# A change to a kernel

A Trainium2 kernel in Tile. Each change is traced through the code before it is run; then its result is given, and at the end why.

## The inputs

From the reference program:

~~~python
D_MODEL = 1024
BATCH = 1
SEQ = 2048
DEPTH = 1
DEC_BATCH = 8
DEC_SEQ = 16
PAST_LEN = 1024
CHUNK = 64
MIX_WIDTH = D_MODEL
RET_WIDTH = MIX_WIDTH // 2
RET_HEADS = 4
RET_HEAD_DIM = RET_WIDTH // RET_HEADS
SSM_WIDTH = MIX_WIDTH - RET_WIDTH
SSM_GROUP = 16
SSM_GROUPS = SSM_WIDTH // SSM_GROUP
SSM_STATE = 64
IN_WIDTH = 4 * RET_WIDTH + 2 * SSM_WIDTH
ROPE_BASE = 10000.0
EPS = 1e-6
DT_MIN = 1e-3
DT_MAX = 1e-1
LAMBDA_RE_MAX = -1e-4
kernel_name = "retnet_s5_parallel_heads_stream_step"
_first_inputs = setup_inputs
_narrow_inputs = setup_inputs
~~~

The reference program's inputs, by name, type and shape:

~~~text
x_prompt: float32 [1, 2048, 1024]
x_sample: float32 [8, 16, 1024]
state_ret: float32 [1, 8, 4, 128, 128]
state_ssm_re: float32 [1, 8, 32, 64]
state_ssm_im: float32 [1, 8, 32, 64]
norm_g: float32 [1, 1024]
w_in: float32 [1, 1024, 3072]
ret_norm_g: float32 [1, 4, 128]
ssm_lambda_re: float32 [1, 32, 64]
ssm_lambda_im: float32 [1, 32, 64]
ssm_log_step: float32 [1, 32]
ssm_b_re: float32 [1, 32, 64, 16]
ssm_b_im: float32 [1, 32, 64, 16]
ssm_c_re: float32 [1, 32, 16, 64]
ssm_c_im: float32 [1, 32, 16, 64]
ssm_d: float32 [1, 512]
w_glu: float32 [1, 512, 512]
b_glu: float32 [1, 512]
w_out: float32 [1, 1024, 1024]
final_norm_g: float32 [1024]
~~~

## The kernel

This version passes the check below. Parts that the changes do not touch are left out, as marked.

~~~python
import math
from contextlib import ExitStack
import numpy as np
import concourse.bass as bass
import concourse.tile as tile
from concourse import mybir
from concourse._compat import with_exitstack
# ... lines 8 to 13 stand in the diff
PSUM = bass.MemoryType.PSUM
DRAM = bass.MemoryType.DRAM
D = 1024
NK = 8
NH = 4
# ... lines 19 to 24 stand in the diff
    m, l = np.arange(128)[:, None], np.arange(128)[None, :]
    c[:, 0:128] = m <= l
    c[:, 128:256] = (m <= l) & (m // 16 == l // 16)
    t = np.arange(128)
    i = t % 16
    even = (t // 16) % 2 == 0
    for h in range(NH):
        sc = 128.0 ** -0.5
        c[:, 256 + h] = GAM[h] ** (127 - t) * sc
        c[:, 260 + h] = GAM[h] ** (15 - i) * sc
        c[:, 264 + h] = GAM[h] ** (15 - i) * sc * even
# ... lines 36 to 43 left out
    half = 64
    inv = (10000.0 ** (-np.arange(half) / half)).astype(np.float32)
    pos = np.concatenate([np.arange(2048), np.tile(1024 + np.arange(16), 8)]).astype(np.float32)
    ang = (pos[:, None] * inv[None, :]).astype(np.float32).astype(np.float64)
    rot = np.concatenate([np.cos(ang), np.sin(ang)], axis=1)
    return np.eye(128, dtype=np.float32), c.astype(np.float32), rot.astype(np.float32)
@with_exitstack
def kernel_body(ctx: ExitStack, tc: tile.TileContext, eye, cst, rot, x_prompt, x_sample, state_ret,
# ... lines 52 to 55 left out
    dma = nc.sync.dma_start
    act = nc.scalar.activation
    V = nc.vector
    G = nc.gpsimd
    mm = nc.tensor.matmul
    tr = nc.tensor.transpose
    def dap(t, off, ap):
        return bass.AP(tensor=t.tensor, offset=t.offset + off, ap=ap)
    def pool(name, bufs=1, st=ctx, **kw):
        return st.enter_context(tc.tile_pool(name=name, bufs=bufs, **kw))
    def right(name, st):
        return pool(name, st=st, side="right", reuse_waits="tile")
# ... lines 68 to 75 stand in the diff
    ud = dr.tile([512, 8, NCOL], F32, name="ud")
    gd = dr.tile([512, 8, NCOL], F32, name="gd")
    yd = dr.tile([512, 8, 280], F32, name="yd")
    od = dr.tile([17, 128, NH, 128], F32, name="od")
    td = dr.tile([32, 128, 128], F32, name="td")
    wd = dr.tile([16, 128, 4, 128], F32, name="wd")
# ... lines 82 to 101 stand in the diff
    def orow(t):
        src = y_prompt if t < 16 else y_sample
        return dap(src, (t * 128 * D) if t < 16 else 0, [[D, 128], [1, D]])
    def rsqrt_col(out, ss, eb, tmp):
# ... lines 106 to 124 stand in the diff
            p = pbank(bank, "hnps")
# ... lines 126 to 141 stand in the diff
            dma(o, self.src)
# ... lines 143 to 168 stand in the diff
        def __init__(self):
            self.off, self.named = 0, {}
        def __call__(self, name, shape, bufs=1, share=None):
            if name not in self.named:
                n = int(np.prod(shape[1:]))
                if share is None:
# ... lines 175 to 181 left out
            o = q[0] + (q[3] % q[2]) * q[1]
            q[3] += 1
            v = zf[:shape[0], o:o + q[1]]
            if len(shape) > 2:
# ... lines 186 to 223 stand in the diff
    def warm_up(n):
        for _ in range(n):
            mm(pw[:, 0:128], warm, warm, start=True, stop=True)
    warm_up(13)
    def idle(n):
        for _ in range(n):
            yield 1
    def s5_setup():
        n16 = [128, 16]
        L3 = sa("L3", [16, 3, 128])
# ... lines 234 to 242 left out
        for r, src in ((0, b_re), (1, b_im)):
            dma(Bm[:, r], dap(src, 0, [[16, 128], [2048, 16], [1, 16]]))
        for r, src in ((0, c_re), (1, c_im)):
# ... lines 246 to 252 left out
        pt = pbank("sc", "lamps")
# ... lines 254 to 265 left out
        pt = pbank("o", "hps")
# ... lines 267 to 271 left out
        pt = pbank("sc", "cps")
# ... lines 273 to 277 left out
        WS = sa("WS", [128, 6, 192], share="ws")
        def exp_(out, x, n):
            M = 12582912.0 + 127.0
            t0, t1, t2, t3 = (WS[:, i, 0:n] for i in range(4))
# ... lines 282 to 300 left out
        TH = sa("TH", [128, 12, 16])
# ... lines 302 to 310 left out
        CS = sa("CS", [128, 2, 12, 16])
        M0 = 12582912.0
        th = TH.rearrange("p a b -> p (a b)")
        cs, sn = (CS[:, i].rearrange("p a b -> p (a b)") for i in range(2))
        t0, t1, t2, t3, kf, m = (WS[:, i, :] for i in range(6))
        cq, sq = kf, m
# ... lines 317 to 332 left out
        V.scalar_tensor_tensor(t1, t1, 1.0, th, op0=OP.add, op1=OP.mult)
# ... lines 334 to 348 left out
        t0, t1, t2 = z(), z(), z()
# ... lines 350 to 403 left out
        for b4 in range(8):
# ... lines 405 to 408 left out
            for q in range(2):
                g = g0 + q
                cb = [Ct[:, r, g, None, :].to_broadcast([128, 9, 16]) for r in range(2)]
# ... lines 412 to 449 left out
            src = ka[:, 112:240]
# ... lines 451 to 461 left out
        for E, nmax, i0 in ((EB, 32, 3), (EA, 8, 8)):
# ... lines 463 to 465 left out
            while n <= nmax:
# ... lines 467 to 469 left out
                if 1 < n < nmax:
                    sh = [128, 16, n - 1]
                    ub = [CS[:, r, i, :, None].to_broadcast(sh) for r in range(2)]
                    yield from cmul(E[:, :, 0, n + 1:2 * n], E[:, :, 1, n + 1:2 * n], E[:, :, 0, 1:n], E[:, :, 1, 1:n], ub[0], ub[1], sh)
# ... lines 474 to 476 left out
    p = pbank("st", "smps")
    tr(p[:, 0:8], smalls[0:8, 0, :], ident[:8, :8])
    tr(p[:, 8:12], smalls[0:4, 1, :], ident[:4, :4])
    tr(p[:, 12:16], smalls[0:4, 2, :], ident[:4, :4])
    DT = sa("DT", [64, 8])
# ... lines 482 to 498 stand in the diff
    pend_store = []
# ... lines 500 to 507 stand in the diff
        if ci == 0 and not gate:
            nm = ("ct", "tw", "wt", "ws")[cb]
            off = sa.named[nm][0]
# ... lines 511 to 545 stand in the diff
            mm(self.pj, hl, w[:, 0, :], start=False, stop=k == NK - 1)
# ... lines 547 to 571 stand in the diff
                tr(p[:, q * 128:(q + 1) * 128], self.rot[:, q].rearrange("p a d -> p (a d)"), ident)
            self.qkT = tp.tile([128, 2, 128], F32, name="qkT", bufs=2)
            act(self.qkT, p[:, 0:256].rearrange("p (q n) -> p q n", q=2), AF.Copy)
        def r2(self):
            p = pbank("sc", "scps")
            mm(p[:, 0:128], self.qkT[:, 1, :], self.qkT[:, 0, :], start=True, stop=True)
            self.sm = tp.tile([128, 128], F32, tag="sm", name="sm", bufs=1)
# ... lines 579 to 581 left out
        def stats(self, o):
            h_ = self.h
            s = tp.tile([128, 4], F32, name="ss", bufs=2)
# ... lines 585 to 589 left out
        def r3(self):
            h_, t = self.h, self.t
# ... lines 592 to 606 left out
        def r3s_load(self):
            self.Sb = tp.tile([128, 8, 128], F32, tag="Sb", name="Sb", bufs=1)
            dma(self.Sb, dap(state_ret, self.h * 16384, [[128, 128], [65536, 8], [1, 128]]))
        def r3s(self):
            h_ = self.h
            Sb = self.Sb
# ... lines 613 to 619 left out
        def state(self, q):
            Sb = self.Sb
# ... lines 622 to 634 left out
        def r4(self):
            p = pbank("tr", "onps")
            tr(p[:, 0:128], self.on, ident)
            onT = tp.tile([128, 128], F32, name="onT", bufs=2)
            act(onT, p[:, 0:128], AF.Copy, scale=rgT[:, self.h:self.h + 1])
            self.onT = onT
        def st(self):
            dma(dap(od, self.t * 65536 + self.h * 128, [[512, 128], [1, 128]]), self.onT)
    stream, hooks = [], {}
# ... lines 644 to 704 stand in the diff
        hook(n + 13, s.r1)
        hook(n + 15, s.r2)
        if s.t < 16:
            hook(n + 21, s.r3)
            hook(n + 26, s.r4)
            hook(n + 30, s.st)
        else:
            hook(n, s.r3s_load)
            hook(n + 17, s.r3s)
            hook(n + 23, s.r3s2)
            for q in range(4):
# ... lines 716 to 729 stand in the diff
        hook(i, hns[t].stat)
# ... lines 731 to 749 stand in the diff
    class S5:
        def __init__(self, g):
            self.g = g
        def load_v(self):
            g = self.g
            x = xp.tile([128, D], F32, tag="x", name="uraw", bufs=2)
            self.ur = x[:, 0:2 * NCOL].rearrange("p (e n) -> p e n", e=2)
            self.vr = x[:, 2 * NCOL:2 * NCOL + 256].rearrange("p (e n) -> p e n", e=2)
            dma(self.vr, dap(wd, g * 65536, [[512, 128], [128, 2], [1, 128]]))
            for e in range(2):
                dma(self.ur[:, e, :], dap(ud, (2 * g + e) * 16 * 8 * NCOL, [[NCOL, 8], [8 * NCOL, 16], [1, NCOL]]))
        def load_y(self):
# ... lines 762 to 767 left out
        def split_u(self, l):
            if l == 0:
                self.U = s5("U5", [128, 2, 2, NCOL], F32R, 2)
                act(self.U[:, 0], self.ur, AF.Copy)
            else:
                V.tensor_tensor(self.U[:, 1], self.ur, self.U[:, 0].bitcast(F32), OP.subtract)
        def split_v(self, l):
            if l == 0:
                self.wv = s5("wv", [128, 2, 2, 128], F32R)
                act(self.wv[:, 0], self.vr, AF.Copy)
            else:
                V.tensor_tensor(self.wv[:, 1], self.vr, self.wv[:, 0].bitcast(F32), OP.subtract)
        def split_c(self, l):
            if l == 0:
                self.wc = s5("wc", [128, 2, 4, 128], F32R)
                act(self.wc[:, 0], self.cr, AF.Copy)
            else:
                V.tensor_tensor(self.wc[:, 1], self.cr, self.wc[:, 0].bitcast(F32), OP.subtract)
        def split_h(self, l):
            H, g = self.H, self.g
            if l == 0:
                self.hl = s5("hl", [128, 2, 2, NCOL], F32R)
                act(self.hl[:, 0], H, AF.Copy)
                G.tensor_copy(finp[:, :, g:g + 1], H[:, :, 256:257])
                for e in range(2):
                    G.tensor_copy(fins[:, e, :, g:g + 1], H[:, e, 259:281:3, None])
            else:
                V.tensor_tensor(self.hl[:, 1], H, self.hl[:, 0].bitcast(F32), OP.subtract)
        def tables(self, i):
# ... lines 797 to 800 left out
            E = self.E
# ... lines 802 to 805 left out
            ev = [E[:, r, 0:256].rearrange("p (a b) -> p a b", a=8) for r in range(2)]
# ... lines 807 to 832 left out
        def rot1(self, i):
            E = self.E
            if i == 0:
                self.t4 = [s5(f"q{j}", [128, NCOL]) for j in range(4)]
            v, e = ((0, 0), (1, 1), (1, 0), (0, 1))[i]
            V.tensor_tensor(self.t4[i][:, 1:], self.Vs[:, v, :], E[:, e, 1:], OP.mult)
        def rot2(self, i):
            t4 = self.t4
            if i == 0:
                self.Dv = s5("dh", [128, 2, NCOL])
                V.memset(self.Dv[:, :, 0:1], 0.0)
            Dv = self.Dv
            G.tensor_tensor(Dv[:, i, 1:], t4[2 * i][:, 1:], t4[2 * i + 1][:, 1:], OP.subtract if i else OP.add)
            G.tensor_copy(Dv[:, i, 257:280:3], h0[:, i, self.g::16])
        def scan(self, i):
            if i == 0:
                self.Gs = s5("Vs", [128, 2, NCOL])
            V.tensor_tensor_scan(self.Gs[:, i, :], self.Rm, self.Dv[:, i, :], 0.0, OP.mult, OP.add)
        def unrot(self, i):
            E, Gs = self.E, self.Gs
            if i == 0:
                self.t4 = [s5(f"q{j}", [128, NCOL]) for j in range(4)]
            t4 = self.t4
            V.tensor_tensor(t4[2 * i], Gs[:, 0, :], E[:, i, :], OP.mult)
            G.tensor_tensor(t4[2 * i + 1], Gs[:, 1, :], E[:, 1 - i, :], OP.mult)
        def states(self, i):
            t4 = self.t4
            if i == 0:
                self.H = s5("dh", [128, 2, NCOL])
            e, r = i // 2, i % 2
            q = slice(e * 64, (e + 1) * 64)
            V.tensor_tensor(self.H[r * 64:r * 64 + 64, e, :], t4[2 * r][q], t4[2 * r + 1][q], OP.add if r else OP.subtract)
# ... lines 865 to 873 left out
            self.ys = ubp.tile([128, 560], F32, tag="ub", name="ysb", bufs=2).rearrange("p (e n) -> p e n", e=2)
            for e in range(2):
                act(self.ys[:, e, :], self.py[e][:, 0:280], AF.Copy)
        def gelu1(self):
            self.gw = s5("gw", [128, 2, 280])
            act(self.gw, self.ys, AF.Square, scale=0.044715 ** 0.5)
        def gelu2(self):
            V.scalar_tensor_tensor(self.gw, self.gw, 1.0, self.ys, op0=OP.add, op1=OP.mult)
        def gelu3(self):
            act(self.gw, self.gw, AF.Tanh, scale=0.7978845608028654)
        def gelu4(self):
            V.scalar_tensor_tensor(self.ys, self.gw, 1.0, self.ys, op0=OP.add, op1=OP.mult)
        def store(self):
            for e in range(2):
# ... lines 888 to 1033 stand in the diff
                    sh = dict(t=8)
                    mv = m[:, 4 + cb, :, :].rearrange("p l (j t) -> p l j t", t=8)
                    act(mv[:, 0], z, AF.Copy)
                    V.tensor_tensor(mv[:, 1], z, mv[:, 0].bitcast(F32), OP.subtract)
                else:
                    mv = m[:, 4 + cb, :, :].rearrange("p l (b h t) -> p l b h t", h=2, t=8)
                    for hf in range(2):
                        z = zbuf[0][:, cb, :, 257 + hf:257 + hf + 22:3].rearrange("p t b -> p b t")
# ... lines 1042 to 1048 stand in the diff
            for k in range(NK):
                w = wo[hf][k].t
                mm(p, m[:, k, 0, :], w[:, 0, cw], start=k == 0, stop=False)
                mm(p, m[:, k, 0, :], w[:, 1, cw], start=False, stop=False)
                mm(p, m[:, k, 1, :], w[:, 0, cw], start=False, stop=k == NK - 1)
            if lo == 0:
                self.s = zp.tile([128, 8], F32, name="fs", bufs=2)
                self.r = zp.tile([128, D], F32, name="res", bufs=2)
            V.tensor_tensor(self.x[:, c], p, self.x[:, c], OP.add)
            act(self.r[:, c], self.x[:, c], AF.Square, scale=1.0 / 32.0, accum_out=self.s[:, i:i + 1])
# ... lines 1059 to 1064 left out
        def last(self):
# ... lines 1066 to 1078 left out
            act(self.r[:, 0:512], x[:, 0:512], AF.Copy, scale=s[:, 5:6])
            nc.scalar.dma_start(dap(y_sample, 0, [[D, 128], [1, 512]]), self.r[:, 0:512])
        def store(self):
            dma(orow(self.t), self.r)
    outs = [Out(t) for t in range(17)]
    hook(G0 + 44, outs[0].load)
    hook(G0 + 46, outs[1].load)
    hook(G0 + 58, outs[0].split_o)
    dma(C, cst)
    for t in range(8):
# ... lines 1089 to 1117 stand in the diff
        if t + 1 < 17:
            outs[t + 1].split()
        if t == 16:
            outs[15].store()
            outs[16].last()
# ... lines 1123 to 1125 left out
        if t > 0:
            outs[t - 1].store()
# ... lines 1128 to 1136 left out
def kernel(**inputs):
# ... lines 1138 to 1143 left out
    eye, cst, rot = host_constants()
    arrays, args = {}, []
    for name, a in [("eye", eye), ("cst", cst), ("rot", rot)] + [(n, inputs[n]) for n in _INS]:
        a = _np.ascontiguousarray(a)
        arrays[f"in_{name}_dram"] = a
        args.append(nc.dram_tensor(f"in_{name}_dram", a.shape, _mybir.dt.from_np(a.dtype), kind="ExternalInput").ap())
    for i, shape in enumerate(_OUTS):
        args.append(nc.dram_tensor(f"out_{i}_dram", shape, _mybir.dt.float32, kind="ExternalOutput").ap())
# ... lines 1152 to 1155 left out
~~~

## The check

Each version is built for the chip and then run in the instruction-level simulator with its race detector on. The run must end, and the outputs must be finite and agree with the reference within bounds. A version can fail by a data race, a semaphore race, a deadlock, NaN or inf, wrong values, a read of memory that it has not written, or a refusal by the build. The simulator fills memory that was never written with NaN and refuses most reads of bytes that still belong to an earlier tile. Tile gives a tile its slot at its first write; tiles of one tag take their slots in the order in which the code first writes them, while other ready work may be reordered; a deadlock over slots is found when the kernel is built.

## Change 1, to the kernel above

~~~diff
--- before.py
+++ after.py
@@ -8,6 +8,7 @@
 F32 = mybir.dt.float32
 F32R = mybir.dt.float32r
 BF16 = mybir.dt.bfloat16
+F16 = mybir.dt.float16
 I32 = mybir.dt.int32
 AF = mybir.ActivationFunctionType
 OP = mybir.AluOpType
@@ -19,6 +20,7 @@
 EPS = 1e-6
 NCOL = 281
 CW = 128 * 2 + 24 + NCOL + 16
+HS = 1024.0
 GAM = [1.0 - 2.0 ** (-5.0 - h) for h in range(NH)]
 def host_constants():
     c = np.zeros((128, CW), np.float64)
@@ -68,8 +70,6 @@
     dr = pool("dr", space=DRAM)
     ps = pool("ps", space=PSUM)
     per = pool("per")
-    stM = ctx.enter_context(ExitStack())
-    mid = right("mid", stM)
     ctx.enter_context(tc.manual_schedule())
     def pbank(tag, name):
         return ps.tile([128, 512], F32, tag=tag, name=name, bufs=2 if tag in ("pj", "aux") else 1)
@@ -82,20 +82,20 @@
     C = per.tile([128, CW], F32, name="C")
     ident = per.tile([128, 128], F32, name="ident")
     cmask, smask = C[:, 0:128], C[:, 128:256]
-    vsp, vss, vse, vso = (C[:, 256 + 4 * i:260 + 4 * i] for i in range(4))
     ebp, ebs = C[:, 272:276], C[:, 276:280]
     scanm = C[:, 280:280 + NCOL]
     diag16 = C[:64, 280 + NCOL:]
-    half_ = per.tile([128, 2], F32, name="half_")
+    half_ = per.tile([128, 3], F32, name="half_")
     epsc = half_[:, 0:1]
     nhalf = half_[:, 1:2]
+    epsh = half_[:, 2:3]
     V.memset(epsc, EPS)
     V.memset(nhalf, -0.5)
-    R1 = per.tile([128, 9, NK, 2, 128], F32R, name="R1")
-    rots = mid.tile([128, 9, 128], F32, name="rots")
+    V.memset(epsh, EPS / HS ** 2)
     gcol = per.tile([128, 20], F32, name="gcol")
+    ones = per.tile([128, 128], F32, name="ones")
+    V.memset(ones, 1.0)
     ngT, rgT, bgT, fdT = gcol[:, 0:8], gcol[:, 8:12], gcol[:, 12:16], gcol[:, 16:20]
-    EB = mid.tile([128, 16, 2, 32], F32, name="EB")
     def xrow(t):
         src = x_prompt if t < 16 else x_sample
         return dap(src, (t * 128 * D) if t < 16 else 0, [[D, 128], [1, D]])
@@ -106,19 +106,17 @@
         G.tensor_tensor(tmp, ss, eb, OP.add)
         G.tensor_tensor(out, tmp, nhalf, OP.pow)
     class Hn:
-        def __init__(self, t, slot, pl):
-            self.t, self.slot, self.pl = t, slot, pl
+        def __init__(self, t):
+            self.t = t
         def load(self, buf=None):
-            self.x = self.pl.tile([128, D], F32, tag="x", name="xt", bufs=2) if buf is None else buf()
+            self.x = xp.tile([128, D], F32, tag="x", name="xt", bufs=2) if buf is None else buf()
             dma(self.x, xrow(self.t))
-        def angles(self):
-            dma(rots[:, self.slot, :], dap(rot, self.t * 128 * 128, [[128, 128], [1, 128]]))
         def stat(self):
-            s = self.pl.tile([128, 4], F32, tag="xs", name="xs", bufs=3)
+            s = xp.tile([128, 4], F32, tag="xs", name="xs", bufs=3)
             self.s = s
-            j = R1[:, self.slot, 0:4, :, :].rearrange("p k l n -> p (k l n)")
-            act(j, self.x, AF.Square, scale=1.0 / 32.0, accum_out=s[:, 0:1])
-            rsqrt_col(s[:, 2:3], s[:, 0:1], epsc, s[:, 1:2])
+            j = R1[:, self.t, 0:4, :, :].rearrange("p k l n -> p (k l n)")
+            act(j, self.x, AF.Square, scale=1.0 / (32.0 * HS), accum_out=s[:, 0:1])
+            rsqrt_col(s[:, 2:3], s[:, 0:1], epsh, s[:, 1:2])
         def norm(self):
             V.tensor_scalar(self.x, self.x, self.s[:, 2:3], None, OP.mult)
         def half(self, q, bank="aux"):
@@ -126,16 +124,22 @@
             for j in range(4):
                 k = 4 * q + j
                 tr(p[:, j * 128:(j + 1) * 128], self.x[:, k * 128:(k + 1) * 128], ident)
-            hh = R1[:, self.slot, 4 * q:4 * q + 4, 0, :]
+            hh = R1[:, self.t, 4 * q:4 * q + 4, 0, :]
             pv = p.rearrange("p (k n) -> p k n", k=4)
             act(hh, pv, AF.Copy)
-            V.tensor_tensor(R1[:, self.slot, 4 * q:4 * q + 4, 1, :], pv, hh.bitcast(F32), OP.subtract)
+            V.tensor_tensor(R1[:, self.t, 4 * q:4 * q + 4, 1, :], pv, hh, OP.subtract)
     wr = pool("wr", bufs=3)
+    nraw = [0]
+    def rawtile():
+        nraw[0] += 1
+        i = (nraw[0] - 1) % 8
+        pl = wr if i < 3 or wr2[0] is None else wr2[0]
+        return pl.tile([128, 512], F32, tag="raw", name="raw")
     class Ws:
-        def __init__(self, src, dst, scale=None):
-            self.src, self.dst, self.scale = src, dst, scale
-        def load(self, raw=None):
-            self.raw = wr.tile([128, 512], F32, tag="raw", name="raw") if raw is None else raw
+        def __init__(self, src, dst, scale=None, group=None):
+            self.src, self.dst, self.scale, self.group = src, dst, scale, group
+        def load(self):
+            self.raw = rawtile()
             o = self.raw
             if len(self.src.ap) == 3:
                 o = o.rearrange("p (a b) -> p a b", b=128)
@@ -143,26 +147,60 @@
         def split(self):
             d = self.dst() if callable(self.dst) else self.dst
             self.t = d
-            if self.scale is not None:
-                act(d[:, 0, :], self.raw, AF.Copy, scale=self.scale)
-                V.scalar_tensor_tensor(d[:, 1, :], self.raw, self.scale, d[:, 0, :].bitcast(F32),
-                                       op0=OP.mult, op1=OP.subtract)
+            hi = d[:, 0, :] if self.group else d[:, 0, :].bitcast(F32)
+            sc = self.group.gs[:, self.scale:self.scale + 1] if self.group else self.scale
+            if sc is not None:
+                act(d[:, 0, :], self.raw, AF.Copy, scale=sc)
+                V.scalar_tensor_tensor(d[:, 1, :], self.raw, sc, hi, op0=OP.mult, op1=OP.subtract)
             else:
                 act(d[:, 0, :], self.raw, AF.Copy)
-                V.tensor_tensor(d[:, 1, :], self.raw, d[:, 0, :].bitcast(F32), OP.subtract)
+                V.tensor_tensor(d[:, 1, :], self.raw, hi, OP.subtract)
+    class Group:
+        def __init__(self, srcs, h_=None):
+            self.ws = [Ws(src, wtile, k, self) for k, src in enumerate(srcs)]
+            self.h = h_
+            self.gs = None
+        def square(self, k):
+            if self.gs is None:
+                self.c = per.tile([128, 24], F32, tag="gc", name="gc", bufs=2)
+                self.gs, self.ss = self.c[:, 0:8], self.c[:, 8:16]
+            j = wr.tile([128, 512], BF16, name="wj", bufs=1)
+            act(j, self.ws[k].raw, AF.Square, scale=ngT[:, k:k + 1], accum_out=self.ss[:, k:k + 1])
+        def scale(self, bank="aux"):
+            c = self.c
+            p = pbank(bank, "nps")
+            mm(p[:, 0:8], ones, self.ss, start=True, stop=True)
+            n2, hb, eb = c[:, 16:17], c[:, 17:18].bitcast(I32), c[:, 18:20].bitcast(I32)
+            V.tensor_reduce(n2, p[:, 0:8], mybir.AxisListType.X, OP.add)
+            V.tensor_scalar(hb, n2.bitcast(I32), 24, None, OP.logical_shift_right)
+            V.tensor_scalar(eb[:, 0:1], hb, -1.0, 204.0, OP.mult, OP.add)
+            V.tensor_scalar(eb[:, 1:2], hb, 50.0 - math.log2(HS), None, OP.add)
+            V.tensor_scalar(c[:, 20:22].bitcast(I32), eb, 23, None, OP.logical_shift_left)
+            self.inv = c[:, 21:22]
+            V.tensor_scalar(self.gs, ngT, c[:, 20:21], None, OP.mult)
+            if self.h is not None:
+                self.vs = per.tile([128, 4], F32, tag="hv", name="hv", bufs=2)
+                V.tensor_scalar(self.vs, C[:, 256 + self.h:272 + self.h:4], self.inv, None, OP.mult)
     def pump(gen, n=1):
         for _ in range(n):
             if next(gen, None) is None:
                 return
-    stB = ctx.enter_context(ExitStack())
-    ring = pool("ring", bufs=12)
-    stT = ctx.enter_context(ExitStack())
-    pt_ = pool("pt", st=stT)
+    stR, stT = (ctx.enter_context(ExitStack()) for _ in range(2))
+    wr = pool("wr", bufs=3)
+    xp = pool("xp")
+    ubp = pool("ubp")
+    pt_ = pool("pt")
+    EB = pt_.tile([128, 16, 2, 32], F32, name="EB")
     EA = pt_.tile([128, 16, 2, 9], F32, name="EA")
     h0 = pt_.tile([128, 2, 128], F32, name="h0")
     R8 = pt_.tile([128, 16], F32, name="R8")
     finp = pt_.tile([128, 2, 16], F32, name="finp")
     fins = pt_.tile([128, 2, 8, 16], F32, name="fins")
+    R1 = right("hn", stR).tile([128, 17, NK, 2, 128], F16, name="R1")
+    ring = pool("ring", bufs=16, st=stR, side="right")
+    rots = right("rots", stT).tile([128, 17, 128], F32, name="rots")
+    tp = right("tp", stT)
+    wr2 = [pool("wr2", bufs=5, st=stT, side="right")]
     stP = ctx.enter_context(ExitStack())
     zf = pool("setup", st=stP).tile([128, 8112], F32, name="zf")
     class Carve:
@@ -186,38 +224,35 @@
                 ax = "abcde"[:len(shape) - 1]
                 v = v.rearrange(f"p ({' '.join(ax)}) -> p {' '.join(ax)}", **{a: d for a, d in zip(ax, shape[1:])})
             return v
-    xp = right("xp", stB)
-    ubp = right("ubp", stB)
-    tp = right("tp", stB)
     sa = Carve()
     for nm, n_ in (("ct", 576), ("wt", 512), ("tw", 576), ("ws", 1152), ("cw", 1024), ("Bm2", 1024)):
         sa(nm, [128, n_])
-    first_raw = [sa.named[nm][0] + 512 * i for nm in ("ws", "cw", "Bm2") for i in range(2)]
-    wtile = lambda: ring.tile([128, 2, 512], F32R, tag="w", name="w")
-    chunks = [((0, 1), 0, 0), ((2, 3), 2, 33), ((4, 5, 6, 7), 4, 65), ((8, 9, 10), 0, 129), ((11, 12, 13), 3, 177), ((14, 15, 16), 6, 225)]
-    hns = {t: Hn(t, s0 + i, xp) for ts, s0, _ in chunks for i, t in enumerate(ts)}
-    def ug_ws(gate):
-        return [Ws(dap(w_in, k * 128 * 3072 + (2560 if gate else 2048), [[3072, 128], [1, 512]]), wtile, ngT[:, k:k + 1])
-                for k in range(NK)]
-    def head_ws(h_):
-        return [Ws(dap(w_in, k * 128 * 3072 + h_ * 128, [[3072, 128], [512, 4], [1, 128]]), wtile, ngT[:, k:k + 1])
-                for k in range(NK)]
-    wu = ug_ws(False)
+    wtile = lambda: ring.tile([128, 2, 512], F16, tag="w", name="w")
+    chunks = [((0, 1), 0), ((2, 3), 33), ((4, 5, 6, 7), 65), ((8, 9, 10), 129), ((11, 12, 13), 177), ((14, 15, 16), 225)]
+    hns = {t: Hn(t) for t in range(17)}
+    def ug_group(gate):
+        return Group([dap(w_in, k * 128 * 3072 + (2560 if gate else 2048), [[3072, 128], [1, 512]]) for k in range(NK)])
+    def head_group(h_):
+        return Group([dap(w_in, k * 128 * 3072 + h_ * 128, [[3072, 128], [512, 4], [1, 128]]) for k in range(NK)], h_)
+    gu = ug_group(False)
+    wu = gu.ws
     smalls = sa("smalls", [32, 4, 128], share="wt")
     hns[0].load()
+    dma(smalls[0:8, 0, :], dap(norm_g, 0, [[128, 8], [1, 128]]))
+    dma(ident, eye)
+    wu[0].load()
+    wu[1].load()
     hns[1].load()
-    dma(ident, eye)
-    dma(smalls[0:8, 0, :], dap(norm_g, 0, [[128, 8], [1, 128]]))
     dma(smalls[0:4, 1, :], dap(ret_norm_g, 0, [[128, 4], [1, 128]]))
     dma(smalls[0:4, 2, :], dap(b_glu, 0, [[128, 4], [1, 128]]))
     dma(smalls[0:8, 3, 0:64], dap(ssm_d, 0, [[64, 8], [1, 64]]))
     Sst = tp.tile([128, NH, 2, 128], F32, name="Sst", bufs=1)
     spare_x = [lambda: tp.tile([128, D], F32, tag="Sb", name="xs_", bufs=1),
                lambda: Sst.rearrange("p h a e -> p (h a e)")]
-    for k in range(NK):
-        wu[k].load(zf[:, first_raw[k]:first_raw[k] + 512] if k < 6 else None)
-        if k in (3, 5):
-            hns[2 + k // 4].load(spare_x[k // 4])
+    for k in range(2, NK):
+        wu[k].load()
+    hns[2].load(spare_x[0])
+    hns[3].load(spare_x[1])
     warm = sa("ct", [128, 576])[:, 0:128]
     V.memset(warm, 0.0)
     pw = pbank("pj", "warm")
@@ -482,17 +517,25 @@
     tr(p[:64, 16:24], smalls[0:8, 3, 0:64], ident[:8, :8])
     warm_up(2)
     hns[0].stat()
-    hns[1].stat()
     act(gcol[:, 0:16], p[:, 0:16], AF.Copy)
     act(DT, p[:64, 16:24], AF.Copy)
     hns[0].norm()
+    gu.square(0)
+    gu.square(1)
+    hns[0].half(0, "aux")
+    hns[0].half(1, "tr")
+    hns[1].stat()
     hns[1].norm()
+    gu.square(2)
+    gu.square(3)
+    gu.square(4)
+    hns[1].half(0, "aux")
+    hns[1].half(1, "st")
+    for k in range(5, NK):
+        gu.square(k)
+    gu.scale()
     wu[0].split()
-    hns[0].half(0, "aux")
-    hns[1].half(0, "tr")
     wu[1].split()
-    hns[0].half(1, "aux")
-    hns[1].half(1, "st")
     V.tensor_scalar(bgT, bgT, 0.5, None, OP.mult)
     hns[4].load()
     hns[5].load()
@@ -500,8 +543,8 @@
     def flush_store(keep=0):
         while len(pend_store) > keep:
             pend_store.pop(0)()
-    def evac(ci, cb, gate, pj):
-        ts, _, i0 = chunks[ci]
+    def evac(ci, cb, grp, gate, pj):
+        ts, i0 = chunks[ci]
         nt = len(ts)
         W = nt * 16 + (1 if i0 == 0 else 0)
         npr, o = nt * 16, 0
@@ -511,35 +554,40 @@
             ub = zf[:, off:off + 512].rearrange("p (s j) -> p s j", s=8)
         else:
             ub = ubp.tile([128, 560], F32, tag="ub", name="ub", bufs=2)[:, 0:512].rearrange("p (s j) -> p s j", s=8)
-        fn = AF.Silu if gate else AF.Copy
         dst = gd if gate else ud
+        if gate:
+            ev = lambda o_, i_: act(o_, i_, AF.Silu, scale=grp.inv)
+        elif cb % 2:
+            ev = lambda o_, i_: act(o_, i_, AF.Copy, scale=grp.inv)
+        else:
+            ev = lambda o_, i_: V.tensor_scalar(o_, i_, grp.inv, None, OP.mult)
         if i0 == 0:
             V.memset(ub[:, :, 0:1], 0.0)
             o = 1
         if 16 in ts:
             npr, W = 32, 56
             V.memset(ub[:, :, 32:56].rearrange("p s (b h) -> p s b h", h=3)[:, :, :, 0:1], 0.0)
-        act(ub[:, :, o:o + npr].rearrange("p s j -> p j s"), pj[:, :npr * 8].rearrange("p (j s) -> p j s", s=8), fn)
+        ev(ub[:, :, o:o + npr].rearrange("p s j -> p j s"), pj[:, :npr * 8].rearrange("p (j s) -> p j s", s=8))
         if 16 in ts:
             for hf in range(2):
-                act(ub[:, :, 33 + hf:33 + hf + 22:3].rearrange("p s b -> p b s"),
-                    pj[:, 256:384].rearrange("p (b h s) -> p b h s", h=2, s=8)[:, :, hf, :], fn)
+                ev(ub[:, :, 33 + hf:33 + hf + 22:3].rearrange("p s b -> p b s"),
+                   pj[:, 256:384].rearrange("p (b h s) -> p b h s", h=2, s=8)[:, :, hf, :])
         pend_store.append(lambda: dma(dap(dst, cb * 128 * 8 * NCOL + i0, [[8 * NCOL, 128], [NCOL, 8], [1, W]]), ub[:, :, 0:W]))
-    def ug_mm(o, w, k, cb, s0, nt):
-        hh = R1[:, s0:s0 + nt, k, 0, :]
-        hl = R1[:, s0:s0 + nt, k, 1, :]
+    def ug_mm(o, w, k, cb, t0, nt):
+        hh = R1[:, t0:t0 + nt, k, 0, :]
+        hl = R1[:, t0:t0 + nt, k, 1, :]
         c = slice(cb * 128, (cb + 1) * 128)
         ov = o[:, :nt * 128].rearrange("p (t n) -> p t n", t=nt)
         mm(ov, w[:, 0, c], hh, start=k == 0, stop=False)
         mm(ov, w[:, 0, c], hl, start=False, stop=False)
         mm(ov, w[:, 1, c], hh, start=False, stop=k == NK - 1)
     class Step:
-        def __init__(self, h_, t, slot, ws):
-            self.h, self.t, self.slot, self.ws = h_, t, slot, ws
+        def __init__(self, h_, t, grp):
+            self.h, self.t, self.grp, self.ws = h_, t, grp, grp.ws
         def proj(self, k):
             if k == 0:
                 self.pj = pbank("pj", "pj")
-            hh, hl = R1[:, self.slot, k, 0, :], R1[:, self.slot, k, 1, :]
+            hh, hl = R1[:, self.t, k, 0, :], R1[:, self.t, k, 1, :]
             w = self.ws[k].t
             mm(self.pj, hh, w[:, 0, :], start=k == 0, stop=False)
             mm(self.pj, hh, w[:, 1, :], start=False, stop=False)
@@ -547,25 +595,26 @@
         def r0(self):
             h_, t = self.h, self.t
             pj = self.pj
-            ct = rots[:, self.slot, 0:64]
-            st_ = rots[:, self.slot, 64:128]
+            ct = rots[:, t, 0:64]
+            st_ = rots[:, t, 64:128]
+            inv, vs = self.grp.inv, self.grp.vs
             A = tp.tile([128, 2, 2, 64], F32, tag="A", name="A", bufs=1)
             Pm = tp.tile([128, 2, 2, 64], F32, tag="Pm", name="Pm", bufs=1)
             for o, c in ((Pm, st_), (A, ct)):
-                V.tensor_tensor(o.rearrange("p q a d -> p (q a) d"), pj[:, 0:256].rearrange("p (q d) -> p q d", q=4),
-                                c[:, None, :].to_broadcast([128, 4, 64]), OP.mult)
+                V.scalar_tensor_tensor(o.rearrange("p q a d -> p (q a) d"), pj[:, 0:256].rearrange("p (q d) -> p q d", q=4),
+                                       inv, c[:, None, :].to_broadcast([128, 4, 64]), op0=OP.mult, op1=OP.mult)
             self.rot = tp.tile([128, 2, 2, 64], F32, name="rot", bufs=2)
             for a in range(2):
                 G.tensor_tensor(self.rot[:, :, a, :], A[:, :, a, :], Pm[:, :, 1 - a, :], OP.add if a else OP.subtract)
             self.vt = tp.tile([128, 128], F32, name="vt", bufs=2)
-            vs = vsp if t < 16 else vss
-            act(self.vt, pj[:, 256:384], AF.Copy, scale=vs[:, h_:h_ + 1])
+            i = 0 if t < 16 else 1
+            act(self.vt, pj[:, 256:384], AF.Copy, scale=vs[:, i:i + 1])
             if t == 16:
                 self.v2 = tp.tile([128, 2, 128], F32, name="v2", bufs=1)
-                act(self.v2[:, 0, :], pj[:, 256:384], AF.Copy, scale=vse[:, h_:h_ + 1])
-                act(self.v2[:, 1, :], pj[:, 256:384], AF.Copy, scale=vso[:, h_:h_ + 1])
+                act(self.v2[:, 0, :], pj[:, 256:384], AF.Copy, scale=vs[:, 2:3])
+                act(self.v2[:, 1, :], pj[:, 256:384], AF.Copy, scale=vs[:, 3:4])
             self.gg = tp.tile([128, 128], F32, name="gg", bufs=2)
-            act(self.gg, pj[:, 384:512], AF.Silu)
+            act(self.gg, pj[:, 384:512], AF.Silu, scale=inv)
         def r1(self):
             p = pbank("tr", "qkps")
             for q in range(2):
@@ -644,61 +693,59 @@
     def hook(i, f):
         hooks.setdefault(max(int(i), 0), []).append(f)
     groups = []
-    def add_group(ws, first, last):
-        groups.append((ws, first, last))
-    def add_ug(cis, gate, ws):
+    def add_group(grp, first, last):
+        groups.append((grp, first, last))
+    def add_ug(gate, grp):
+        ws = grp.ws
         first = len(stream)
-        for ci in cis:
-            ts, s0, _ = chunks[ci]
-            nt = len(ts)
+        for ci, (ts, _) in enumerate(chunks):
+            t0, nt = ts[0], len(ts)
             if ci == 0 and not gate:
                 banks = {}
-                def slot(k, s0=s0, nt=nt, banks=banks):
+                def slot(k, t0=t0, nt=nt, banks=banks):
                     if k == 0:
                         for cb, q in enumerate(("pj", "pj", "sc", "o")):
                             banks[cb] = pbank(q, "ups")
                     for cb in range(4):
-                        ug_mm(banks[cb], ws[k].t, k, cb, s0, nt)
+                        ug_mm(banks[cb], ws[k].t, k, cb, t0, nt)
                 for k in range(NK):
                     stream.append(lambda k=k, slot=slot: slot(k))
                 for cb in range(4):
-                    hook(len(stream) - 1, lambda cb=cb, ci=ci, banks=banks: evac(ci, cb, gate, banks[cb]))
+                    hook(len(stream) - 1, lambda cb=cb, ci=ci, banks=banks: evac(ci, cb, grp, gate, banks[cb]))
+                hook(len(stream) + 3, flush_store)
                 continue
             for cb in range(4):
                 cur = {}
-                def slot(k, cb=cb, s0=s0, nt=nt, cur=cur):
+                def slot(k, cb=cb, t0=t0, nt=nt, cur=cur):
                     if k == 0:
                         cur[0] = pbank("pj", "ups")
-                    ug_mm(cur[0], ws[k].t, k, cb, s0, nt)
+                    ug_mm(cur[0], ws[k].t, k, cb, t0, nt)
                 for k in range(NK):
                     stream.append(lambda k=k, slot=slot: slot(k))
-                hook(len(stream) - 1, lambda cb=cb, ci=ci, cur=cur: evac(ci, cb, gate, cur[0]))
-                hook(len(stream) + 4, flush_store)
-        add_group(ws, first, len(stream) - NK)
+                hook(len(stream) - 1, lambda cb=cb, ci=ci, cur=cur: evac(ci, cb, grp, gate, cur[0]))
+                hook(len(stream) + (-1 if gate and ci == 5 else 4), flush_store)
+        add_group(grp, first, len(stream) - NK)
     seq = []
     def add_head(h_, tiles):
-        ws = head_ws(h_)
+        grp = head_group(h_)
         first = len(stream)
         for t in tiles:
-            st_ = Step(h_, t, hns[t].slot, ws)
+            st_ = Step(h_, t, grp)
             st_.at = len(stream)
             seq.append(st_)
             for k in range(NK):
                 stream.append(lambda k=k, st_=st_: st_.proj(k))
-        add_group(ws, first, len(stream) - NK)
-    add_ug((0, 1, 2), False, wu)
-    add_ug((0, 1, 2), True, ug_ws(True))
+        add_group(grp, first, len(stream) - NK)
+    add_ug(False, gu)
     B0 = len(stream)
     for h_ in range(NH):
-        add_head(h_, range(8))
-    C0 = len(stream)
-    add_ug((3, 4, 5), False, ug_ws(False))
-    C1 = len(stream)
-    add_ug((3, 4, 5), True, ug_ws(True))
+        add_head(h_, [0, 1, 2, 3, 4, 5, 6, 7, 16] + list(range(8, 16)))
     D0 = len(stream)
-    for h_ in range(NH):
-        add_head(h_, [16] + list(range(8, 16)))
+    add_ug(True, ug_group(True))
     G0 = len(stream)
+    SP0 = 290
+    C1 = SP0 + 14
+    PER = 35
     for s in seq:
         n = s.at
         hook(n + 7, s.r0)
@@ -716,14 +763,12 @@
                 hook(n + 18 + 2 * q, lambda s=s, q=q: s.state(q))
             hook(n + 28, s.r4)
             hook(n + 31, s.st)
-    def prep(t, i, load, lat=9):
+    def prep(t, i, lat, gap=2):
         hn = hns[t]
-        if load is not None:
-            hook(load, hn.load)
         hook(i, hn.stat)
         hook(i + 4, hn.norm)
         hook(i + lat, lambda: hn.half(0))
-        hook(i + lat + 2, lambda: hn.half(1))
+        hook(i + lat + gap, lambda: hn.half(1))
     for k in range(2, NK):
         hook((0, 0, 1, 2, 3, 4)[k - 2], wu[k].split)
     for t, i, j in ((2, 1, 4), (3, 3, 6)):
@@ -731,19 +776,16 @@
         hook(i + 1, hns[t].norm)
         hook(j, lambda t=t: hns[t].half(0))
         hook(j, lambda t=t: hns[t].half(1))
-    hook(7, lambda: hns[6].load(spare_x[0]))
-    hook(8, lambda: hns[7].load(spare_x[1]))
-    for t, i, lat in ((4, 7, 12), (5, 8, 16), (6, 14, 15), (7, 19, 15)):
-        prep(t, i, None, lat)
-    for t in range(8):
-        hook(64 + 4 * t, hns[t].angles)
-    prep(16, B0 + 40, B0 + 20)
-    hook(B0 + 41, hns[16].angles)
-    for i in range(8):
-        t = 8 + i
-        n = B0 + 24 * 8 + 8 * i
-        prep(t, n + 8, n - 1)
-        hook(n + 20, hns[t].angles)
+    for t, i, lat in ((4, 7, 12), (5, 8, 16), (6, 14, 15), (7, 19, 15),
+                      (8, 42, 9), (9, 49, 9), (10, 56, 9), (11, 72, 10), (12, 79, 10), (13, 87, 9),
+                      (14, 104, 10), (15, 112, 10), (16, 119, 10)):
+        prep(t, i, lat)
+    for t, i, sp_ in ((6, 7, 0), (7, 8, 1), (8, 22, None), (9, 27, None), (10, 32, 0), (11, 37, 1), (12, 54, None),
+                      (13, 61, None), (14, 68, 0), (15, 85, 1), (16, 93, None)):
+        hook(i, lambda t=t, sp_=sp_: hns[t].load(None if sp_ is None else spare_x[sp_]))
+    for i in range(5):
+        t, n = 4 * i, 1 if i == 4 else 4
+        hook(64 + 14 * i, lambda t=t, n=n: dma(rots[:, t:t + n, :], dap(rot, t * 16384, [[128, 128], [16384, n], [1, 128]])))
     sp = [None]
     def s5(name, shape, dt=F32, bufs=1):
         return sp[0].tile(shape, dt, tag=name, name=name, bufs=bufs)
@@ -888,146 +930,140 @@
                 dma(dap(yd, (2 * self.g + e) * 16 * 8 * 280, [[280, 8], [8 * 280, 16], [1, 280]]), self.ys[:, e, :])
     gps = [S5(g) for g in range(16)]
     for g, q in enumerate(gps):
-        n = C1 + 10 + 20 * g
-        hook(n - 12, q.load_v)
-        hook(n + 2, q.load_y)
-        for i, j in enumerate((-4, -3)):
-            hook(n + j, lambda q=q, i=i: q.split_v(i))
-        for i, j in enumerate((-4, -3)):
-            hook(n + j, lambda q=q, i=i: q.split_u(i))
-        for i, j in enumerate((-1, 0, 1, 2, 3)):
-            hook(n + j, lambda q=q, i=i: q.tables(i))
-        hook(n + 3, q.v)
-        for i, j in enumerate((4, 5, 6, 7)):
-            hook(n + j, lambda q=q, i=i: q.rot1(i))
-        for i, j in enumerate((8, 10)):
-            hook(n + j, lambda q=q, i=i: q.rot2(i))
-        for i, j in enumerate((10, 11)):
-            hook(n + j, lambda q=q, i=i: q.scan(i))
-        for i, j in enumerate((12, 13)):
-            hook(n + j, lambda q=q, i=i: q.unrot(i))
-        for i, j in enumerate((15, 16, 17, 18)):
-            hook(n + j, lambda q=q, i=i: q.states(i))
-        for i, j in enumerate((19, 21)):
-            hook(n + j, lambda q=q, i=i: q.split_c(i))
-        for i, j in enumerate((20, 22)):
-            hook(n + j, lambda q=q, i=i: q.split_h(i))
-        hook(n + 27, q.y)
-        hook(n + 27, q.out)
-        hook(n + 28, q.gelu1)
-        hook(n + 29, q.gelu2)
-        hook(n + 31, q.gelu3)
-        hook(n + 33, q.gelu4)
-        hook(n + 35, q.store)
-    S5END = C1 + 10 + 20 * 15 + 40
+        n = C1 + PER * g
+        hook(n - 18, q.load_v)
+        hook(n + 3, q.load_y)
+        for f, at in ((q.split_v, (-7, -5)), (q.split_u, (-6, -4)), (q.tables, (-2, 0, 2, 4, 6)), (q.rot1, (7, 8, 10, 12)),
+                      (q.rot2, (14, 17)), (q.scan, (18, 20)), (q.unrot, (21, 23)), (q.states, (26, 27, 29, 31)),
+                      (q.split_c, (28, 32)), (q.split_h, (33, 36))):
+            for i, j in enumerate(at):
+                hook(n + j, lambda f=f, i=i: f(i))
+        hook(n + 5, q.v)
+        hook(n + 41, q.y)
+        hook(n + 41, q.out)
+        hook(n + 43, q.gelu1)
+        hook(n + 45, q.gelu2)
+        hook(n + 48, q.gelu3)
+        hook(n + 51, q.gelu4)
+        hook(n + 54, q.store)
+    S5END = C1 + PER * 15 + 56
     def ssm_states():
         pt = pbank("aux", "fps")
         for r in range(2):
             tr(pt[:16, r * 128:(r + 1) * 128], finp[:, r, :], ident)
         for r in range(2):
             tr(pt[:, 256 + r * 128:384 + r * 128], fins[:, r].rearrange("p b g -> p (b g)"), ident)
-        so = tp.tile([128, 4, 128], F32, tag="Sb", name="so", bufs=1)
+        so = s5("E5", [128, 2, NCOL]).rearrange("p r n -> p (r n)")[:, 0:512].rearrange("p (a b) -> p a b", a=4)
         act(so[:16, 0:2, :], pt[:16, 0:256].rearrange("p (r n) -> p r n", r=2), AF.Copy)
         act(so[:, 2:4, :], pt[:, 256:512].rearrange("p (r n) -> p r n", r=2), AF.Copy)
         for r, (dp, ds) in enumerate(((hre_prompt, hre_sample), (him_prompt, him_sample))):
             for e in range(2):
                 dma(dap(dp, e * 64, [[128, 16], [1, 64]]), so[:16, e, r * 64:(r + 1) * 64])
                 dma(dap(ds, e * 64, [[128, 128], [1, 64]]), so[:, 2 + e, r * 64:(r + 1) * 64])
-    hook(S5END - 4, ssm_states)
-    R1f = R1.rearrange("p a k l n -> p (a k l n)")
+    hook(S5END - 12, ssm_states)
     wo = [[Ws(dap(w_out, k * 128 * D + hf * 512, [[D, 128], [1, 512]]),
-              wtile if hf == 0 else R1f[:, 2048 + 1024 * k:3072 + 1024 * k].rearrange("p (l n) -> p l n", l=2),
-              0.25 if k >= 4 else None)
+              lambda: zp.tile([128, 2, 512], F32R, tag="wo", name="wo", bufs=16), 0.25 if k >= 4 else None)
            for k in range(NK)] for hf in range(2)]
-    wgl = [Ws(dap(w_glu, k * 128 * 512, [[512, 128], [1, 512]]), wtile) for k in range(4)]
-    a = seq[-9].at
+    wgl = [Ws(dap(w_glu, k * 128 * 512, [[512, 128], [1, 512]]),
+              lambda k=k: s5(("U5", "U5", "wc", "hl")[k], [128, 2, 512], F32R, (2, 2, 1, 1)[k])) for k in range(4)]
     plan = []
     for i in range(1, len(groups)):
-        ws = groups[i][0]
+        grp = groups[i][0]
         _, f0, l0 = groups[i - 1]
-        for k in range(4):
-            plan.append((f0 + (l0 - f0) * (k + 1) // 5, ws[k]))
-        for k in range(4, 8):
-            plan.append((l0 + 2 * k - 7, ws[k]))
-    _, f0, l0 = groups[-1]
+        if i == 1:
+            ld, sq, sc, sp_ = 46, 70, 122, [126 + 4 * k for k in range(8)]
+        else:
+            ld, sq, sc, sp_ = f0 + 8, f0 + 26, f0 + 72, [f0 + 78 + 7 * k for k in range(8)]
+        for k in range(8):
+            hook(ld + (4 if i == 1 else 5) * k, grp.ws[k].load)
+            hook(sq + 5 * k, lambda grp=grp, k=k: grp.square(k))
+            hook(sp_[k], grp.ws[k].split)
+        hook(sc, grp.scale)
     for k in range(4):
-        plan.append((f0 + 4 * k + 4, wgl[k]))
+        plan.append((S5END + 1 + 3 * k, wgl[k]))
     for k in range(8):
-        plan.append((a + 24 + 4 * k + 2, wo[1][k]))
-    for k in range(8):
-        plan.append((G0 + 6 * k + 4, wo[0][k]))
-    plan.sort(key=lambda q: q[0])
+        for hf in range(2):
+            plan.append((G0 + 4 + 3 * (2 * k + hf), wo[hf][k]))
     for j, (n, w) in enumerate(plan):
         hook(max(n - 12, plan[j - 3][0] if j > 2 else 7), w.load)
         hook(n, w.split)
-    zhl = [R1f[:, 10240 + 2240 * i:12480 + 2240 * i].rearrange("p (k l n) -> p k l n", k=4, l=2) for i in range(2)]
     class Glu:
         def __init__(self, t):
-            self.t = t
+            self.t, self.th = t, {}
         def loadz(self):
             t = self.t
             dma(zbuf[0][:, :, t, :], dap(yd, t * 280, [[8 * 280, 128], [128 * 8 * 280, 4], [1, 280]]))
         def loadg(self):
             t = self.t
-            pl, tg = ((xp, "x") if t < 2 else (tp, "Sb") if t == 2 else (zp, "i1"))
-            self.g = pl.tile([128, 4, 280], F32, tag=tg, name="gt", bufs=1 if t == 2 else 2)
+            pl, tg = (xp, "x") if t < 2 else (zp, "i1")
+            self.g = pl.tile([128, 4, 280], F32, tag=tg, name="gt", bufs=2)
             dma(self.g, dap(gd, t * NCOL + 1, [[8 * NCOL, 128], [128 * 8 * NCOL, 4], [1, 280]]))
         def split(self):
-            z = zbuf[0][:, :, self.t, :]
-            hl = zhl[self.t % 2]
-            act(hl[:, :, 0, :], z, AF.Copy)
-            V.tensor_tensor(hl[:, :, 1, :], z, hl[:, :, 0, :].bitcast(F32), OP.subtract)
+            t = self.t
+            if t % 2:
+                m = zp.tile([128, 4, 2, 280], F32R, tag="mh", name="zhl", bufs=2)
+                self.hl = [m[:, k] for k in range(4)]
+                act(m[:, :, 0, :], zbuf[0][:, :, t, :], AF.Copy)
+                V.tensor_tensor(m[:, :, 1, :], zbuf[0][:, :, t, :], m[:, :, 0, :].bitcast(F32), OP.subtract)
+                return
+            self.hl = [s5(tg, [128, 2, 280], F32R) for tg in ("E5", "gw", "Vs", "dh")]
+            for k, h in enumerate(self.hl):
+                z = zbuf[0][:, k, t, :]
+                act(h[:, 0, :], z, AF.Copy)
+                V.tensor_tensor(h[:, 1, :], z, h[:, 0, :].bitcast(F32), OP.subtract)
         def mmul(self, k2):
             cb, k0 = k2 // 2, 2 * (k2 % 2)
-            hl = zhl[self.t % 2]
             if k0 == 0:
                 self.p = pbank("pj", "glps")[:, 0:280]
             p = self.p
             c = slice(cb * 128, (cb + 1) * 128)
             for k in (k0, k0 + 1):
-                wt = wgl[k].t
-                mm(p, wt[:, 0, c], hl[:, k, 0, :], start=k == 0, stop=False)
-                mm(p, wt[:, 0, c], hl[:, k, 1, :], start=False, stop=False)
-                mm(p, wt[:, 1, c], hl[:, k, 0, :], start=False, stop=k == 3)
-        def gate(self, k2):
-            if k2 % 2 == 0:
-                return
-            cb = k2 // 2
-            pl, tg = (tp, ("A", "Pm")[cb % 2]) if self.t < 3 else (zp, "th")
-            th = pl.tile([128, 280], F32, tag=tg, name="th", bufs=1 if self.t < 3 else 3)
+                wt, hl = wgl[k].t, self.hl[k]
+                mm(p, wt[:, 0, c], hl[:, 0, :], start=k == 0, stop=False)
+                mm(p, wt[:, 0, c], hl[:, 1, :], start=False, stop=False)
+                mm(p, wt[:, 1, c], hl[:, 0, :], start=False, stop=k == 3)
+        def tanh(self, cb):
+            pl, tg, bufs = ([(sp[0], q, 1) for q in ("q0", "q1", "q2", "q3", "Rm", "wv")] + [(ubp, "ub", 2)] * 2)[(4 * self.t + cb) % 8]
+            th = self.th[cb] = pl.tile([128, 280], F32, tag=tg, name="th", bufs=bufs)
             act(th, self.p, AF.Tanh, scale=0.25, bias=bgT[:, cb:cb + 1])
+        def gate(self, cb):
+            th = self.th[cb]
             z = zbuf[0][:, cb, self.t, :]
             V.scalar_tensor_tensor(th, th, 1.0, z, op0=OP.add, op1=OP.mult)
             G.tensor_tensor(z, th, self.g[:, cb, :], OP.mult)
     zbuf = [None]
     glus = [Glu(t) for t in range(8)]
     for t in range(8):
-        hook(S5END + 1 + (3 * t if t < 2 else 14 + 6 * t), glus[t].loadz)
-    hook(G0 - 6, glus[0].split)
+        hook(S5END + 1 + (2 * t if t < 2 else 4 + 5 * t), glus[t].loadz)
+    hook(G0 - 3, glus[0].split)
     hook(G0 + 1, glus[1].split)
-    hook(G0 - 20, glus[0].loadg)
-    hook(G0 - 14, glus[1].loadg)
+    hook(G0 + 1, glus[0].loadg)
+    hook(G0 + 3, glus[1].loadg)
     for t in range(6):
         hook(G0 + 8 * t + 7, glus[t + 2].split)
-        hook(G0 + (1, 24, 25, 33, 41, 49)[t], glus[t + 2].loadg)
-    mh = [R1f[:, 10240 + 2048 * i:12288 + 2048 * i].rearrange("p (k l n) -> p k l n", k=8, l=2) for i in range(2)]
+        hook(G0 + (4, 5, 23, 30, 38, 45)[t], glus[t + 2].loadg)
+    for t in range(8):
+        for cb in range(4):
+            n = G0 + 8 * t + 2 * cb + 1
+            hook(n, lambda t=t, cb=cb: glus[t].tanh(cb))
+            hook(n + (10, 9, 7, 5, 4, 3, 1, 0)[t], lambda t=t, cb=cb: glus[t].gate(cb))
     class Out:
         def __init__(self, t):
             self.t = t
         def load(self):
             self.o = zp.tile([128, 4, 128], F32, name="ot", bufs=2)
             dma(self.o, dap(od, self.t * 65536, [[512, 128], [128, 4], [1, 128]]))
-            self.x = zp.tile([128, D], F32, name="xo", bufs=2)
+            self.x = xp.tile([128, D], F32, tag="x", name="xo", bufs=2)
             dma(self.x, xrow(self.t))
         def split_o(self):
-            m = mh[self.t % 2]
+            m = self.m = zp.tile([128, 8, 2, 128], F32R, tag="mh", name="mh", bufs=2)
             act(m[:, 0:4, 0, :], self.o, AF.Copy)
             V.tensor_tensor(m[:, 0:4, 1, :], self.o, m[:, 0:4, 0, :].bitcast(F32), OP.subtract)
         def split(self):
             t = self.t
-            m = mh[t % 2]
             if t > 0:
                 self.split_o()
+            m = self.m
             for cb in range(4):
                 if t < 16:
                     z = zbuf[0][:, cb, :, 16 * t:16 * t + 16].rearrange("p t j -> p j t")
@@ -1042,7 +1078,7 @@
                         act(mv[:, 0, :, hf, :], z, AF.Copy)
                         V.tensor_tensor(mv[:, 1, :, hf, :], z, mv[:, 0, :, hf, :].bitcast(F32), OP.subtract)
         def mmul(self, i, lo, hi):
-            m = mh[self.t % 2]
+            m = self.m
             hf, n, c = lo // 512, hi - lo, slice(lo, hi)
             cw = slice(lo - 512 * hf, hi - 512 * hf)
             p = pbank("aux" if i % 2 else "pj", "outps")[:, 0:n]
@@ -1089,29 +1125,28 @@
         for k in range(NK):
             def slot(t=t, k=k):
                 glus[t].mmul(k)
-                glus[t].gate(k)
             stream.append(slot)
-    npump = 1
+    zp = None
     for i, slot in enumerate(stream):
-        if i == G0 + 24:
-            stB.close()
-            stM.close()
+        if i == D0 + 40:
+            wr2[0] = None
+            stT.close()
+        if i == G0:
+            stR.close()
             zp = right("zp", ctx)
         slot()
         for f in hooks.pop(i, ()):
             f()
         if i == S5END:
-            stP.close()
-            stT.close()
             zbuf[0] = pool("zb").tile([128, 4, 8, 280], F32, name="zb")
-        if i >= 40 and i % 2 == 0:
+        if 34 <= i < SP0 and i % 10 not in (1, 4, 7):
             pump(setup)
-        if i == C0:
+        if i == SP0:
             assert next(setup, None) is None
             stP.close()
             sp[0] = pool("s5", st=stP)
     assert not hooks, hooks
-    fg = zp.tile([128, D], F32, name="fg")
+    fg = zp.tile([128, D], F32, tag="i1", name="fg", bufs=2)
     dma(fg, dap(final_g, 0, [[0, 128], [1, D]]))
     outs[0].split()
     for t in range(17):
~~~

### Trace

1. The diff, in order.
 - Adds `F16`, `HS = 1024.0`, `epsh`, `ones`; drops `mid` and `vsp..vso`.
 - `Hn` drops slots and indexes `R1[:, self.t]`; R1 is F16 with 17 tiles.
 - `rawtile` (3 in `wr`, 5 in `wr2`), `Ws` with `group`, and `Group` (`wj`, `gc`, `hv`, an aux bank).
 - Pools move: right side `hn`, `ring` (16), `rots`, `tp`, `wr2`; left `wr` (bound again), `xp`, `ubp`, `pt_`.
 - Startup reordered; `evac`, `r0` take `grp.inv`.
 - Stream: one u group, heads over 17 tiles, one gate group; S5 at period 35.
 - Tail: `wo`, `mh` and `zhl` in `zp`, `wgl`, the even tiles' `hl` and most `th` in S5 tags; new closing points and pump rule.

2. Can F16 overflow or lose the result? `stat` squares x/(32·1024), so the sum is mean/2^20; with `epsh` = EPS/2^20 the rsqrt is 1024 times the old one. A normalised row of 1024 entries is at most 32 in magnitude, so at most 32768, below 65504. The residual is kept as a second F16. `stat` dumps its squares into R1 as junk, and `half` overwrites both planes later; the sum goes to the F32 `s`. The range closes.

3. Weight scale. `hb` = exponent >> 1 (shift 24). Column 20 gets exponent field 204−hb, factor 2^(77−hb); column 21 gets hb+40, factor 2^(hb−87). Their product is 2^-10 = 1/HS, exactly undoing both scales. The Frobenius norm is below 2^(hb−62.5), so every scaled entry stays below 2^14.5, finite in F16. A typical entry is about 16, leaving the low half's 2^-24 floor negligible. `eb` is int32 with small exact values.

4. Who writes `gc` before it is read? `square(0..7)` writes `ss`, `scale` reads all eight through `ones`, then writes 16 to 21 and `gs`. At startup squares 0–1, 2–4 and 5–7 precede `gu.scale()`, and `gcol` is written before them. `C[:, 256+h:272+h:4]` gives exactly four columns, and `dma(C, cst)` comes before the stream. One PSUM operand per Vector instruction: `pv` with SBUF `hh`, or `pj` with SBUF rotation, which agrees with the Trainium skill's PSUM rule. The low halves are written by Vector to SBUF, not PSUM.

5. Stream numbers. The u group is 8 + 5·32 = 168, so B0 = 168; D0 = 168 + 4·17·8 = 712; G0 = 712 + 192 = 904. C1 = 304, S5END = 304 + 525 + 56 = 885.

6. Are R1 tiles ready? Chunk 1 starts at 8, tiles 2 and 3 are written at 4 and 6. Chunk 2 at 40: tile 7 ends at 36. Chunk 3 at 72: tile 10 ends at 67. Chunk 4 at 104: tile 13 at 98. Chunk 5 at 136: tile 16 at 131. Loads follow the old readers: tile 8 at 22 after tile 4's 21, 11 at 37 after 36, 15 at 85 after 84, 16 at 93 after 91. `rots` is complete at 120, before the first `r0` at 175.

7. Raws and ring. Group 1 loads 46–74, splits 126–154; group 2 loads from 176. Head group f0 splits until f0+127 and the next loads at f0+144. Ring holds two groups of 8; the matmuls of the group two back end before the newer's first split. `gc` and `hv` with two slots: group 0's last `inv` read is at 167, group 2's first square at 194.

8. Closing pools. At 752 `stT` closes; the last `st` from a head is at 704+30 = 734, the last gate split at 703. `wr2[0] = None` sends later raws to `wr`: load j is registered after split j−3, at the same index or later. `stR` closes at 904 after the last gate matmul at 903; the first `wo` split is at 908. Right-side order of closing is innermost first.

9. Tag `ub`, two slots: does the longer `ys` life (n+41 to n+54) cross two evacuations? For g=12 `ys` lives 765–778, evacuations at 767 and 775. The tile of 767 is stored at 772, so one slot is free at 775. At the tightest later case, 870–883, the tile of 871 is flushed at 876 before 879. Slots come from a free pool, so each finds one.

10. Tag `i1`: `loadg` of tile 4 comes at G0+23, while tile 2's gate ends at G0+30. Does that cycle? The DMA waits on the sync queue. Gates up to G0+30 sit behind splits up to G0+28, whose loads were queued by G0+19. Tile 5: load at 30, gate of tile 3 ends at 36, split 34 was loaded at 25. Tile 6: load 38, gates end 43, split 43 was loaded at 34. Tile 7: load 45, gates end 50, split 49 was loaded at 40. Nothing the gates need is behind the waiting DMA; a stall only.

11. Reused S5 tags. `E5` is last read at 852 by `unrot`, `ssm_states` writes at 873, Glu 0 at 901. `gw` ends at 880. Even tiles' `hl` is rewritten at G0+7 after `mmul(7)` of that slot. `th` repeats every 16 trips; its longest gate delay is 10. `mh`: tile 7's half is needed to G0+63; `split_o` at G0+58 takes tile 5's slot, free since G0+47. `xo` at G0+44 follows tile 1's gate, G0+24. `wgl` sizes, 4096 bytes, fit `U5`, `hl` (4496) and `wc` (4096).

12. Space. At startup: `hn` 69632, `ring` 32768, `zf` 32448, `wr2` 10240, `rots` 8704, `xp` about 8.2K, `pt_` about 7.5K, `wr` 7168, `ubp` 4480, `per` about 4K, plus `tp`. Part of `tp` and the S5 tables is left out, so no total can be formed. The tail holds `wo` 65536, `mh` 17920 and `zb` 35840 after `hn`, `ring` and `tp` are gone.

13. Setup now has 179 pumps where 193 were made, and `load_v(0)` reads `wd` at 286, before the assert at 290. The yields are left out; the printed loop over `b4` stands before the `E` tables, so the early group's part is plausibly done.

14. Forecast: no printed line yields a fault. The riskiest new access is tile 4's `loadg` at G0+23 against tile 2's gates, closed by the loads at n−9 that run ahead of it. What remains open is unseen: the setup length and the space in `tp`. A pass is expected.

Verdict before the run: it passes the check (chance of passing: 75 in 100).

### Result

The version passed the check.

## Why change 1 passed

A near version produced NaN or inf:

~~~text
NonfiniteError: gd_66 has 21504 nan elements, 15%
~~~

From that version to this one:

~~~diff
--- before.py
+++ after.py
@@ -724,5 +724,5 @@
                     stream.append(lambda k=k, slot=slot: slot(k))
                 hook(len(stream) - 1, lambda cb=cb, ci=ci, cur=cur: evac(ci, cb, grp, gate, cur[0]))
-                hook(len(stream) + 4, flush_store)
+                hook(len(stream) + (-1 if gate and ci == 5 else 4), flush_store)
         add_group(grp, first, len(stream) - NK)
     seq = []
@@ -990,5 +990,5 @@
     class Glu:
         def __init__(self, t):
-            self.t = t
+            self.t, self.th = t, {}
         def loadz(self):
             t = self.t
@@ -1023,10 +1023,10 @@
                 mm(p, wt[:, 0, c], hl[:, 1, :], start=False, stop=False)
                 mm(p, wt[:, 1, c], hl[:, 0, :], start=False, stop=k == 3)
-        def gate(self, k2):
-            if k2 % 2 == 0:
-                return
-            cb = k2 // 2
-            th = s5(f"q{cb}", [128, 280])
+        def tanh(self, cb):
+            pl, tg, bufs = ([(sp[0], q, 1) for q in ("q0", "q1", "q2", "q3", "Rm", "wv")] + [(ubp, "ub", 2)] * 2)[(4 * self.t + cb) % 8]
+            th = self.th[cb] = pl.tile([128, 280], F32, tag=tg, name="th", bufs=bufs)
             act(th, self.p, AF.Tanh, scale=0.25, bias=bgT[:, cb:cb + 1])
+        def gate(self, cb):
+            th = self.th[cb]
             z = zbuf[0][:, cb, self.t, :]
             V.scalar_tensor_tensor(th, th, 1.0, z, op0=OP.add, op1=OP.mult)
@@ -1038,9 +1038,14 @@
     hook(G0 - 3, glus[0].split)
     hook(G0 + 1, glus[1].split)
-    hook(S5END + 4, glus[0].loadg)
-    hook(S5END + 6, glus[1].loadg)
+    hook(G0 + 1, glus[0].loadg)
+    hook(G0 + 3, glus[1].loadg)
     for t in range(6):
         hook(G0 + 8 * t + 7, glus[t + 2].split)
-        hook(G0 + (1, 2, 18, 26, 34, 42)[t], glus[t + 2].loadg)
+        hook(G0 + (4, 5, 23, 30, 38, 45)[t], glus[t + 2].loadg)
+    for t in range(8):
+        for cb in range(4):
+            n = G0 + 8 * t + 2 * cb + 1
+            hook(n, lambda t=t, cb=cb: glus[t].tanh(cb))
+            hook(n + (10, 9, 7, 5, 4, 3, 1, 0)[t], lambda t=t, cb=cb: glus[t].gate(cb))
     class Out:
         def __init__(self, t):
@@ -1121,5 +1126,4 @@
             def slot(t=t, k=k):
                 glus[t].mmul(k)
-                glus[t].gate(k)
             stream.append(slot)
     zp = None
~~~

The easiest break is the DRAM hand-over of the gate values. `evac` only queues its store in `pend_store`; `flush_store` issues it, and `loadg` reads all four 128-row blocks of `gd`. A load issued ahead of the store in code reads unwritten bytes, because Tile follows the written order. That rule comes from the code and the message.

With D0 = 712, the last gate chunk is evacuated at 879, 887, 895 and 903. In the near version the flushes came four indices after the next slot's start: 884, 892, 900, 908. `hook(S5END + 4, glus[0].loadg)` fired at 889, when only block 0 was stored. Missing were 3 blocks × 128 rows × 56 columns = 21504 elements, of a read of 128·4·280 = 143360: the message's 15 %.

Here `hook(len(stream) + (-1 if gate and ci == 5 else 4), flush_store)` flushes at the evacuation's own index, registered after it, so the last store is issued at 903. `hook(G0 + 1, glus[0].loadg)` loads at 905. Both lines are needed: with the old flush, block 3 would still leave at 908 (not run).

On a chip. No chip run of this version is shown, and a pass in the simulator leaves that open.

The trace in hindsight. The forecast was right. The trace did not meet the deciding check, though: steps 5 and 9 compute G0 = 904 and the evacuation indices, and step 10 follows `loadg`, but only for slots of tag `i1`. No step asks whether the last store into `gd` at 903 precedes the first load at 905; step 14 names the `i1` slots as the riskiest access instead. The pass settles the doubts of steps 12 and 13, space with the left-out `tp` tiles and the setup length under 179 pumps; both rested on left-out lines.

To carry over. When a change moves loads of a DRAM scratch tensor or the deferred stores that fill it, list the index of every last store and of the first load, and check that each block the load covers has been issued before it.
